# A change to a kernel

A Trainium2 kernel in raw Bass. Each change is traced through the code before it is run; then its result is given, and at the end why.

## The inputs

From the reference program:

~~~python
D_MODEL = 1024
BATCH = 1
SEQ = 512
DEPTH = 2
HEAD_DIM = 64
EPS = 1e-6
N_BRANCH = 3
CONV_WIDTH = D_MODEL
CONV_KERNEL = 31
RET_HEADS = 4
RET_QK_DIM = D_MODEL // RET_HEADS
RET_V_DIM = 2 * RET_QK_DIM
RET_CHUNK = 128
RET_THETA = 10000.0
ATTN_HEADS = D_MODEL // HEAD_DIM
ATTN_KV_HEADS = 4
ATTN_WINDOW = 128
ATTN_BLOCK = 128
ROPE_THETA = 500000.0
ROPE_DIM = HEAD_DIM // 4
IN_SPLITS = (
    2 * CONV_WIDTH,
    CONV_WIDTH,
    RET_HEADS * RET_QK_DIM,
    RET_HEADS * RET_QK_DIM,
    RET_HEADS * RET_V_DIM,
    RET_HEADS * RET_V_DIM,
    ATTN_HEADS * HEAD_DIM,
    ATTN_KV_HEADS * HEAD_DIM,
    ATTN_KV_HEADS * HEAD_DIM,
    ATTN_HEADS * HEAD_DIM,
    N_BRANCH * D_MODEL,
)
IN_WIDTH = sum(IN_SPLITS)
DEPTH_2 = 1
CHUNK = 64
GM_BLOCK = 128
GM_GROUP_DIM = 128
GM_WIDTH = D_MODEL
GM_GROUPS = GM_WIDTH // GM_GROUP_DIM
HG_DK = 128
HG_DV = 128
HG_HEADS = D_MODEL // 128
HG_KWIDTH = HG_HEADS * HG_DK
HG_WIDTH = HG_HEADS * HG_DV
HG_CHUNK = 16
def setup_inputs(seed=0):
    out = dict(first_inputs(seed))
    for name, value in second_inputs(seed + 1).items():
        if name != "x":
            out[name + "_2"] = value
    return out
def setup_inputs(seed=0):
    import zlib
    import numpy as np
    out = dict(_drawn_inputs(seed))
    spreads = {}
    factors = {'conv_b': 3.066,
     'conv_ln_g': 5.144,
     'conv_ln_b': 5.909,
     'q_norm_g': 8.0,
     'k_norm_g': 8.0,
     'attn_sink': 8.0}
    for name, (base, spread) in spreads.items():
        noise = np.random.default_rng([zlib.crc32(name.encode()), seed]).standard_normal(out[name].shape)
        drawn = base * np.exp(spread * noise) if base else spread * noise
        out[name] = __import__('jax').numpy.asarray(drawn.astype(out[name].dtype))
    for name, factor in factors.items():
        out[name] = (out[name] * factor).astype(out[name].dtype)
    return out
~~~

## The kernel

This version passes the check below. Parts that the changes do not touch are left out, as marked.

~~~python
import concourse.bass as bass
from concourse import mybir
from contextlib import ExitStack
P = 128
T = 512
PRIMED = 1
D = 1024
NT = D // P
DEPTH = 2
TAPS = 31
PAD = TAPS // 2
EARLY, EARLY_GLU, EARLY_PIECE = 4, 8, 12
# ... lines 13 to 23 left out
LAYER_GROUPS = 39
LAYER_USES = 49
GLU, QKV0, RET, RET3, ATT, ATT_OUT, CONV_GATE, CONV_OUT, RET_GATE, W_OUT = (
# ... lines 27 to 41 left out
U_A, U_B, U_C, U_VT, U_SG, U_T, U_VF, U_DT = 0, 2048, 4096, 6144, 8192, 10240, 12288, 13312
def build(nc, ins, out, xsave):
    f32, f32r, i16, i32 = mybir.dt.float32, mybir.dt.float32r, mybir.dt.int16, mybir.dt.int32
    A = mybir.ActivationFunctionType
    O = mybir.AluOpType
    AX = mybir.AxisListType.X
    ctx = ExitStack()
    with ctx:
        def sb(name, shape, dt=f32):
            return ctx.enter_context(nc.sbuf_tensor(name, shape, dt))
        raw = sb("raw", [P, 2, NT * P])
        whi = sb("whi", [P, 4, NT * P], f32r)
        wlo = sb("wlo", [P, 4, NT * P], f32r)
        hhi = sb("hhi", [P, NT, T], f32r)
        hlo = sb("hlo", [P, NT, T], f32r)
# ... lines 57 to 62 left out
        ident = sb("ident", [P, P])
        ones = sb("ones", [P, P])
# ... lines 65 to 69 left out
        sm = sb("sm", [P, 112])
        lbs = sb("lbs", [P, 40])
        U = sb("U", [P, U_SIZE])
        gem = ctx.enter_context(nc.psum_tensor("gem", [P, 4, T], f32))
        xp = ctx.enter_context(nc.psum_tensor("xp", [P, 4, T], f32))
# ... lines 75 to 83 left out
        QK, OT, ST, SG, TT, VF = (tiles(U_A, 4), tiles(U_B, 4), tiles(U_C, 4), tiles(U_SG, 4),
                                  tiles(U_T, 4), tiles(U_VF, 2))
        VT = tiles(U_VT, 4)
# ... lines 87 to 90 left out
        QR = [U[:, a:a + T] for a in (U_A + 2 * T, U_A + 3 * T, U_C, U_C + T,
# ... lines 92 to 94 left out
        PB = [[U[:, U_T:U_T + T], U[:, U_T + T:U_T + 2 * T]],
# ... lines 96 to 104 left out
        KT, VTK = tiles(11 * T, 4, P), tiles(12 * T, 4, P)
        KES, QDS = (dict(zip(SEGMENTS, [first] + [U[:, n * T:(n + 1) * T] for n in rest]))
                    for first, rest in ((KE, (14, 16, 18)), (QD, (15, 17, 19))))
        SS = tiles(20 * T, 3, P)
# ... lines 109 to 113 left out
        VG = XC = tiles(0, 8)
# ... lines 115 to 117 left out
        GB = U[:, U_T + 1024:U_T + 2048].rearrange("p (a b) -> p a b", a=NT)
        VNT = tiles(U_VF, 2)
        GW2 = tiles(U_SG + 1024, 2)
        NEGLG, NSK, DW = sm[:, 0:8], sm[:, 8:24], sm[:, 24:56]
        EPS, EPS5, ONE = sm[:, 56:57], sm[:, 57:58], sm[:, 58:59]
# ... lines 123 to 128 stand in the diff
        raw_in = [sem(f"raw_in{i}") for i in range(2)]
        hi_done, lo_done, slab_done = sem("hi_done"), sem("lo_done"), sem("slab_done")
        evac = [sem(f"evac{b}") for b in range(4)]
        const_in, x_in, x_out, tab_in, vec_in = (sem(n) for n in ("const_in", "x_in", "x_out", "tab_in", "vec_in"))
        x_first = [sem(f"x_first{i}") for i in range(4)]
        gm_in, gb_in, p_in, out_done = (sem(n) for n in ("gm_in", "gb_in", "p_in", "out_done"))
        consts, passed = sem("consts"), sem("passed")
        sq_ready, sq_added, sq_sum, ssq, rstd = (sem(n) for n in ("sq_ready", "sq_added", "sq_sum", "ssq", "rstd"))
        ln_part, ln_mean, ln_cent, ln_rest, ln_off, ln_dsq, ln_var, ln_mul, ln_out = (sem(n) for n in (
            "ln_part", "ln_mean", "ln_cent", "ln_rest", "ln_off", "ln_dsq", "ln_var", "ln_mul", "ln_out"))
# ... lines 139 to 148 stand in the diff
            "s_done", "m_ready", "p_exp", "r_ready", "p_ready0", "p_ready1"))
        t_done, t_ready, ao_done, ao_read, th_ready = (sem(n) for n in (
            "t_done", "t_ready", "ao_done", "ao_read", "th_ready"))
        csum, cmean, cssq, cvar, crstd, cn, cs = (sem(n) for n in (
            "csum", "cmean", "cssq", "cvar", "crstd", "cn", "cs"))
        lb_arg, lb_exp, lb_ready = (sem(n) for n in ("lb_arg", "lb_exp", "lb_ready"))
        f_ready, lf_ready, scan_done, gap_ready, eb_ready, gap_exp, ke_ready, qd_ready = (sem(n) for n in (
            "f_ready", "lf_ready", "scan_done", "gap_ready", "eb_ready", "gap_exp", "ke_ready", "qd_ready"))
        klev_ready, lev_ready = sem("klev_ready"), sem("lev_ready")
        hg_t, hg_tr, hg_sc, hg_sel, hg_p, hg_up, hg_inter = (sem(n) for n in (
            "hg_t", "hg_tr", "hg_sc", "hg_sel", "hg_p", "hg_up", "hg_inter"))
        hg_osq, hg_var, hg_rstd = sem("hg_osq"), sem("hg_var"), sem("hg_rstd")
        vn_ready, vn_t, vnt_ready, gm_done, gm_read = (sem(n) for n in (
            "vn_ready", "vn_t", "vnt_ready", "gm_done", "gm_read"))
        sg_used = sem("sg_used")
        block = ctx.enter_context(nc.Block())
        def apart(eng):
            eng.sem_inc(passed, 1)
        @block.sync
        def _(sp):
# ... lines 169 to 173 left out
            with sp.Fori(1, N_SLABS // 2) as g:
                for s in range(2):
                    sp.wait_ge(lo_done, g * 2 + (s - 1))
# ... lines 177 to 183 left out
        def _(pool):
            pool.memset(ones[:, :], 1.0).then_inc(consts, 1)
# ... lines 186 to 190 left out
            def low(G, k):
# ... lines 192 to 196 left out
                part.then_inc(lo_done, 1)
            def probabilities(L, t):
                c = t % 3
                pool.wait_ge(r_ready, L * 16 + t // 3 * 2 + c)
                for hf in range(2):
                    last = pool.tensor_scalar(PB[c][hf], PB[c][hf], REC[c][:, hf:hf + 1], None, O.mult)
                last.then_inc(p_ready1, 1)
# ... lines 204 to 226 left out
        def _(pe):
            pe.sem_inc(slab_done, 1)
            pe.wait_ge(consts, 1)
            def gemm(G, k, outs, first=None):
                pe.wait_ge(lo_done, G * 4 + (k + 1))
                for bank, uses, terms in outs:
                    pe.wait_ge(evac[bank], uses + PRIMED)
                    for n, (r, hi, lo) in enumerate(terms):
                        if first is not None:
                            pe.wait_ge(first[0], first[1] + (n + 1))
                        wh = whi[:, k % 4, r * P:(r + 1) * P]
                        wl = wlo[:, k % 4, r * P:(r + 1) * P]
# ... lines 239 to 241 left out
                        mm = pe.matmul(o, wl, hi, start=False, stop=(n == len(terms) - 1))
                mm.then_inc(slab_done, 1)
            def full(G, k, uses, hi, lo, n=NT, first=None, k0=0):
                gemm(G, k, [(k % 4, uses + (k - k0) // 4, [(r, hi[:, r, :], lo[:, r, :]) for r in range(n)])], first)
            def hslab(G, k, uses, first=None, k0=0):
                full(G, k, uses, hhi, hlo, first=first, k0=k0)
            def zslab(G, k, uses, first=None, n=NT, k0=0):
                full(G, k, uses, zhi, zlo, n, first, k0)
            def abreast(G, ks, uses, first, k0=0):
                for r in range(NT):
                    pe.wait_ge(h_ready, first + (r + 1))
                    for k in ks:
                        if r == 0:
                            pe.wait_ge(lo_done, G * 4 + (k + 1))
                            pe.wait_ge(evac[k % 4], uses + (k - k0) // 4 + PRIMED)
                        wh, wl = (w[:, k % 4, r * P:(r + 1) * P] for w in (whi, wlo))
# ... lines 258 to 260 left out
                        mm = pe.matmul(o, wl, hhi[:, r, :], start=False, stop=(r == NT - 1))
                        if r == NT - 1:
                            mm.then_inc(slab_done, 1)
# ... lines 264 to 266 left out
            def square_sum(n, bank):
                pe.wait_ge(sq_sum, n + 1)
                pe.matmul(xp[:, bank, :], ones[:, :], TT[:, 2, :], start=True, stop=False)
                pe.wait_ge(sq_ready, 8 * n + 8)
                pe.matmul(xp[:, bank, :], ones[:, :], TT[:, 1, :], start=False, stop=True).then_inc(ssq, 1)
            def mean_sum(n):
                pe.wait_ge(ln_part, n + 1)
                pe.matmul(xp[:, 0, :], ones[:, :], TT[:, 3, :], start=True, stop=True).then_inc(ln_mean, 1)
            def shifted_sums(n, last):
                pe.wait_ge(ln_rest, (0, None, 1, 2)[n] + 1)
                pe.matmul(xp[:, 1, :], ones[:, :], TT[:, 3, :], start=True, stop=False)
                pe.wait_ge(ln_cent, 8 * n + 8)
                pe.matmul(xp[:, 1, :], ones[:, :], last, start=False, stop=True).then_inc(ln_off, 1)
                square_sum(DEPTH + n, 2)
            def layer(L):
                g0, u0 = L * LAYER_GROUPS, L * LAYER_USES
                square_sum(L, 0)
                abreast(g0 + GLU[0], range(3), u0 + GLU[1], L * 8)
                hslab(g0 + GLU[0], 3, u0 + GLU[1])
                if L == 0:
                    pe.wait_ge(const_in, 16 * 6)
# ... lines 288 to 314 stand in the diff
                        mm = pe.matmul(xp[:, 2 + j % 2, :], QK[:, 2 + r, j * P:(j + 1) * P], QK[:, r, :],
                                       start=(r == 0), stop=(r == 1))
# ... lines 317 to 322 stand in the diff
                    for j in range(4):
                        mm = pe.matmul(xp[:, v % 2, :], VT[:, j, v * P:(v + 1) * P], ST[:, j, :],
                                       start=(j == 0), stop=(j == 3))
                    mm.then_inc(pv_done, 1)
                def gates(G, u, hd):
                    hslab(G, 0, u)
                    scores(hd, 0)
                    scores(hd, 1)
                    hslab(G, 1, u)
                    scores(hd, 2)
                    scores(hd, 3)
                    hslab(G, 2, u)
                    pv(hd, 0)
                    pv(hd, 1)
# ... lines 337 to 380 stand in the diff
                def a_turn(n):
                    pe.wait_ge(a_kn, L * 10 + n + 1)
                    pe.matmul(xp[:, 1, :], rot[:, :], NORMED[n], start=True, stop=True).then_inc(a_rot, 1)
                hslab(G + 2, 0, u + 2)
                pe.wait_ge(conv_done, L * 4 + 4)
                for v in range(2):
                    pe.wait_ge(evac[2 + v], u + 2 + PRIMED)
                    for tb in range(4):
                        mm = pe.transpose(xp[:, 2 + v, tb * P:(tb + 1) * P],
                                          VF[:, v, tb * P:(tb + 1) * P], ident[:, :])
                    mm.then_inc(vt_done, 1)
                for k in range(1, 4):
                    hslab(G + 2, k, u + 2)
# ... lines 394 to 401 left out
                G, u = g0 + ATT[0], u0 + ATT[1]
                def rows(k, a, b):
                    bank, use = (k, u) if k < 4 else (3, u + (k - 3))
                    for r in range(a, b):
                        if r == 0:
                            pe.wait_ge(lo_done, G * 4 + (k + 1))
                            pe.wait_ge(evac[bank], use + PRIMED)
                        wh, wl = (w[:, k % 4, r * P:(r + 1) * P] for w in (whi, wlo))
                        o = gem[:, bank, :]
                        pe.matmul(o, wh, hhi[:, r, :], start=(r == 0), stop=False)
                        pe.matmul(o, wh, hlo[:, r, :], start=False, stop=False)
                        mm = pe.matmul(o, wl, hhi[:, r, :], start=False, stop=(r == NT - 1))
                        if r == NT - 1:
                            mm.then_inc(slab_done, 1)
                def qk(t):
                    p, c = t // 3, t % 3
                    pr = p // 4
                    pe.wait_ge(a_rope, L * 10 + 3 + p)
                    if t == 0:
                        pe.wait_ge(evac[0], u + 1 + PRIMED)
# ... lines 422 to 428 stand in the diff
                        lo, hi = max(n - 1, 0), min(n + 2, 4)
                        for hf in range(2):
                            rows = slice(hf * 64, hf * 64 + 64)
                            mm = pe.matmul(scores_of(t, hf)[:, cols], QR[p][rows, n * P:(n + 1) * P],
                                           KA[rows, pr, lo * P:hi * P], start=True, stop=True)
                    mm.then_inc(s_done, 1)
                def turn_p(t):
# ... lines 436 to 442 left out
                    for hf in range(2):
                        if t:
                            pe.wait_ge(t_ready, L * 48 + (t - 1) * 2 + hf + 1)
                        for b in range(4 if c == 0 else 3):
                            cols = slice(b * P, (b + 1) * P)
                            mm = pe.transpose(xp[:, hf, cols], PB[c][hf][:, cols], ident[:, :])
                        mm.then_inc(t_done, 1)
                def a_pv(t):
# ... lines 451 to 455 left out
                    for n, cols in spans(c):
                        lo, hi = max(n - 1, 0), min(n + 2, 4)
                        for j in range(lo, hi):
                            at = cols.start + (j - lo) * P
                            for hf in range(2):
                                d = slice(hf * 64, hf * 64 + 64)
                                mm = pe.matmul(xp[d, 3, n * P:(n + 1) * P],
                                               VTA[:, j, pr * P + hf * 64:pr * P + hf * 64 + 64], PT[t % 2][hf][:, at:at + P],
                                               start=(j == lo), stop=(j == hi - 1))
                    mm.then_inc(ao_done, 1)
# ... lines 466 to 537 left out
            def head_products(p, G, u, cuts):
                def rows(a, b):
                    for n in range(a, b):
# ... lines 541 to 544 left out
                        wh, wl = (w[:, k, r * P:(r + 1) * P] for w in (whi, wlo))
                        pe.matmul(gem[:, k, :], wh, hhi[:, r, :], start=(r == 0), stop=False)
                        pe.matmul(gem[:, k, :], wh, hlo[:, r, :], start=False, stop=False)
                        mm = pe.matmul(gem[:, k, :], wl, hhi[:, r, :], start=False, stop=(r == NT - 1))
                        if r == NT - 1:
                            mm.then_inc(slab_done, 1)
                def score(bank, keys, queries):
                    for tb in range(4):
                        c = slice(tb * P, (tb + 1) * P)
                        mm = pe.matmul(xp[:, bank, c], keys[:, c], queries[:, c], start=True, stop=True)
# ... lines 555 to 558 left out
                for n, src in enumerate((KES[P], VFH)):
                    for tb in range(4):
                        mm = pe.transpose(xp[:, n, tb * P:(tb + 1) * P], src[:, tb * P:(tb + 1) * P], ident[:, :])
# ... lines 562 to 574 left out
                for tb in range(3):
                    mm = pe.matmul(xp[:, 2, tb * P:(tb + 1) * P], KT[:, tb, :], VTK[:, tb, :], start=True, stop=True)
# ... lines 577 to 582 left out
                for tb in range(1, 4):
                    c = slice(tb * P, (tb + 1) * P)
                    mm = pe.matmul(xp[:, 3, c], SS[:, tb - 1, :], QDS[P][:, c], start=False, stop=(tb == 3),
# ... lines 586 to 611 left out
            def spatial(i):
# ... lines 613 to 615 left out
                for tb in range(4):
                    mm = pe.matmul(xp[:, 2 + i % 2, tb * P:(tb + 1) * P], VNT[:, i % 2, tb * P:(tb + 1) * P],
                                   GW[:, i, :], start=True, stop=True)
                mm.then_inc(gm_done, 1)
            for i in range(NT):
                hslab(BLOCK_G + GM_U, i, BLOCK_U + GM_U)
                pe.wait_ge(vn_ready, i + 1)
                for tb in range(4):
                    mm = pe.transpose(xp[:, i % 2, tb * P:(tb + 1) * P], VG[:, i, tb * P:(tb + 1) * P], ident[:, :])
                mm.then_inc(vn_t, 1)
# ... lines 626 to 637 left out
            for k in range(2):
                pe.wait_ge(lo_done, Gp * 4 + (k + 1))
                pe.wait_ge(h_ready, 8 * DEPTH + 10)
                for j in range(4):
                    pe.wait_ge(evac[j], up + k + PRIMED)
                    for r in range(2):
                        wh, wl = (w[:, k, (2 * j + r) * P:(2 * j + r + 1) * P] for w in (whi, wlo))
                        o = gem[:, j, :]
                        pe.matmul(o, wh, hhi[:, 6 + r, :], start=(r == 0), stop=False)
                        pe.matmul(o, wh, hlo[:, 6 + r, :], start=False, stop=False)
                        mm = pe.matmul(o, wl, hhi[:, 6 + r, :], start=False, stop=(r == 1))
                    if j == 3:
                        mm.then_inc(slab_done, 1)
# ... lines 651 to 653 left out
            for k in range(5, 10):
                hslab(Gp, k, up + 2, k0=2)
            m0, z0 = 0, Z0 + 24
            for n in FF_GROUPS:
                with pe.Fori(0, n // 2) as it:
                    for k in range(2, 6):
                        hslab(Gp + (it + (2 + m0 // 4)), k, up + (it + (4 + m0 // 4)), k0=2)
# ... lines 661 to 665 left out
                        mean_sum(3)
                m0, z0 = m0 + 8, z0 + n
            shifted_sums(3, cv[:, 7, 0:T])
        @block.scalar
# ... lines 670 to 676 stand in the diff
                                             (dist, "dist"), (vec2, "vec2"))):
                act.dma_start(dst[:, :], ins[name]).then_inc(const_in, 16)
            act.dma_start(tab[:, :, :], ins["tab_ret"]).then_inc(tab_in, 16)
            def high(G, k, free=True):
                act.wait_ge(raw_in[k % 2], G * 32 + 16 * (k // 2 + 1))
                if free:
                    act.wait_ge(slab_done, G * 4 + (k - 3) + PRIMED)
                act.activation(whi[:, k % 4, :], raw[:, k % 2, :], A.Copy).then_inc(hi_done, 1)
            def tick(G, k):
                high(G, k + 3)
                act.wait_ge(slab_done, G * 4 + (k + 1) + PRIMED)
            def read(k, dst, func, bias=0.0, scale=1.0, bank=None):
                b = k % 4 if bank is None else bank
                act.activation(dst, gem[:, b, :], func, bias=bias, scale=scale).then_inc(evac[b], 1)
            def log_exp():
                act.preload_act_table_set("natural_log_exp_and_others")
            def inv_sqrt(dst, src, n, eps, count):
                act.activation(dst, src, A.Ln, bias=eps, scale=1.0 / n)
                act.drain()
                act.activation(dst, dst, A.Exp, scale=-0.5).then_inc(count, 1)
            def square(n, i, src):
                if i >= 3:
                    act.wait_ge(sq_added, 5 * n + (i - 2))
                act.activation(TT[:, i % 2 if i else 2, :], src, A.Square).then_inc(sq_ready, 1)
# ... lines 701 to 711 left out
            def affine(n, i, src, gcol, count=None):
                act.wait_ge(ln_mul, (0, None, 8, 16)[n] + i + 1)
                act.activation(yr[:, i, :], src, A.Identity, bias=vec2[:, gcol + NT + i:gcol + NT + i + 1],
                               scale=vec2[:, gcol + i:gcol + i + 1]).then_inc(ln_out if count is None else count, 1)
            log_exp()
            high(0, 0, False)
# ... lines 718 to 721 left out
            high(0, 1, False)
            def layer(L):
                g0, u0 = L * LAYER_GROUPS, L * LAYER_USES
                act.wait_ge(consts, 6)
                norm_root(L, EPS)
                if L == 0:
                    high(0, 2, False)
                act.preload_act_table(A.Sigmoid)
                with act.Fori(0, 4) as it:
                    for k in range(4):
                        tick(g0 + (it + GLU[0]), k)
                        if k % 2 == 0:
                            act.wait_ge(evac[k + 1], u0 + (it + GLU[1]) + PRIMED)
                            read(k, SG[:, k // 2, :], A.Sigmoid)
                log_exp()
                act.wait_ge(vec_in, L * 16 + 16)
# ... lines 738 to 759 stand in the diff
                def gates(G, hd):
                    act.wait_ge(dt_arg, L * 4 + hd + 1)
                    act.activation(DT, DT, A.Exp).then_inc(dt_ready, 1)
                    act.preload_act_table(A.Silu)
                    for k in range(4):
# ... lines 765 to 767 left out
                        tick(G, k)
                        act.wait_ge(z_ready, L * 40 + hd * 4 + PRIMED)
                        read(k, SG[:, k, :], A.Silu)
                    log_exp()
# ... lines 772 to 804 stand in the diff
                read(2, VF[:, 0, :], A.Copy)
                act.wait_ge(ovar, L * 4 + 4)
                inv_sqrt(RS, xp[:, 1, :], T, EPS, orstd)
                tick(G + 1, 3)
                read(3, VF[:, 1, :], A.Copy)
                def a_inv(n):
                    act.wait_ge(a_ssq, L * 10 + n + 1)
                    inv_sqrt(RS, xp[:, 0, :], 64, EPS, a_rs)
# ... lines 813 to 819 stand in the diff
                for k in range(1, 4):
                    tick(G + 2, k)
                    read(k, QR[k], A.Copy)
                    a_inv(k - 1)
                high(G + 3, 3)
                for k in range(3):
                    high(G + 3, k + 4)
                    a_inv(k + 3)
                act.wait_ge(z_ready, L * 40 + 16 + PRIMED)
                G, u = g0 + ATT[0], u0 + ATT[1]
                tick(G, 0)
                read(0, QR[4], A.Copy)
                def turned_p(t):
# ... lines 833 to 835 left out
                    for hf in range(2):
                        act.wait_ge(t_done, L * 48 + t * 2 + hf + 1)
                        act.activation(PT[t % 2][hf][:, 0:w], xp[:, hf, 0:w], A.Copy).then_inc(t_ready, 1)
# ... lines 839 to 848 left out
                for k in range(1, 4):
# ... lines 850 to 853 left out
                    act.wait_ge(slab_done, G * 4 + (k + 1) + PRIMED)
                    read(k, QR[4 + k], A.Copy)
                for t in range(1, 27):
# ... lines 857 to 862 left out
                    if t % 3 == 2 and t < 24:
                        act.wait_ge(slab_done, G * 4 + (4 + p + 1) + PRIMED)
                        act.activation(TH, gem[:, 3, :], A.Tanh, scale=0.5).then_inc(th_ready, 1)
# ... lines 866 to 869 left out
                    if t in (22, 23):
                        for b in ((0, 1), (2,))[t - 22]:
                            act.sem_inc(evac[b], 8)
# ... lines 873 to 877 left out
                def att_gates(it, done=0):
                    for k in range(4):
                        if k >= done:
                            high(Ga + it, k + 3)
                        act.wait_ge(slab_done, (Ga + it) * 4 + (k + 1) + PRIMED)
# ... lines 883 to 1119 left out
        def _(dve):
            tt, ts, stt = dve.tensor_tensor, dve.tensor_scalar, dve.scalar_tensor_tensor
# ... lines 1122 to 1135 left out
            def ln_tiles(n, src, make):
                def center(i):
                    stt(src(i), xp[:, 0, :], -2.0 / D, src(i), O.mult, O.add).then_inc(ln_cent, 1)
                for i in range(4):
# ... lines 1140 to 1143 left out
                    elif i > 1:
                        last = tt(TT[:, 3, :], TT[:, 3, :], src(i), O.add)
# ... lines 1146 to 1193 left out
            def layer(L):
                g0, u0 = L * LAYER_GROUPS, L * LAYER_USES
# ... lines 1196 to 1231 left out
                def conv(i, first, end):
# ... lines 1233 to 1245 left out
                    if end == TAPS:
                        dve.drain()
                        stt(cv[:, i, PAD:PAD + T], xp[:, 3, :], DW[:, TAPS:TAPS + 1], TT[:, 0, :], O.add, O.add)\
                            .then_inc(conv_done, 1)
                        dve.drain()
                def decay_arg(hd):
# ... lines 1252 to 1254 left out
                    ts(U[:, U_T:U_T + 896], dist[:, :], fwd, -1.0, O.mult, O.mult)
                    dve.drain()
                    stt(DT, dist[:, :], bwd, U[:, U_T:U_T + 896], O.mult, O.min).then_inc(dt_arg, 1)
# ... lines 1258 to 1268 left out
                    tt(x2, TT[:, 2, :], TT[:, 3, :], O.add).then_inc(roped, 1)
                def mask_scores(hd):
                    dve.wait_ge(dt_ready, L * 4 + hd + 1)
                    for j in range(4):
# ... lines 1273 to 1289 stand in the diff
                def gated(hd):
                    dve.drain()
                    dve.wait_ge(orstd, L * 4 + hd + 1)
                    for v in range(0, 4, 2):
                        for w in (v, v + 1):
                            tt(OT[:, w, :], OT[:, w, :], RS, O.mult)
                        dve.drain()
                        for w in (v, v + 1):
                            dve.tensor_copy(zhi[:, w, :], OT[:, w, :])
                        dve.drain()
                        for w in (v, v + 1):
                            tt(zlo[:, w, :], OT[:, w, :], zhi[:, w, :].bitcast(f32), O.subtract).then_inc(z_ready, 1)
                def add_out(G, u, ks=range(4)):
                    for k in ks:
                        product(G, k)
                        for j in range(2):
                            b, o = (2 * k + j) % 4, 2 * k + j
                            tt(yr[:, o, :], gem[:, b, :], yr[:, o, :], O.add).then_inc(evac[b], 1)
                G, u = g0 + QKV0[0], u0 + QKV0[1]
                dve.drain()
                dve.wait_ge(lg_ready, L + 1)
                dve.wait_ge(tab_in, L * 32 + 16)
                rope(G, u, 0)
# ... lines 1313 to 1326 stand in the diff
                    rope(G + 1, u + 1, 0)
# ... lines 1328 to 1342 stand in the diff
                ua = u0 + ATT[1]
                def square(n):
                    dve.drain()
                    if n >= 6:
# ... lines 1347 to 1350 left out
                def a_normed(n):
                    x, gcol = NORMED[n], C_KG if n < 2 else C_QG
                    dve.wait_ge(a_rs, L * 10 + n + 1)
                    stt(x, x, vec[:, gcol:gcol + 1], RS, O.mult, O.mult).then_inc(a_kn, 1)
# ... lines 1355 to 1407 left out
                def normalise(t):
# ... lines 1409 to 1418 left out
                    for hf in range(2):
                        for b, (n, cols) in enumerate(spans(0)):
                            x = PB[0][hf][:, cols]
                            last = ts(x, x, REC[0][:, hf * 2 + b:hf * 2 + b + 1], None, O.mult)
# ... lines 1423 to 1461 left out
                def sum8(get, acc):
                    tt(acc, get(0), get(1), O.add)
                    for i in range(2, NT):
                        dve.drain()
                        last = tt(acc, acc, get(i), O.add)
# ... lines 1467 to 1482 left out
                for i in range(1, NT):
                    tt(TT[:, 1 + i % 2, :], y[i], y[i], O.mult)
                    dve.drain()
                    last = tt(TT[:, 0, :], TT[:, 0, :], TT[:, 1 + i % 2, :], O.add)
# ... lines 1487 to 1568 left out
            def el_scan(hd):
# ... lines 1570 to 1572 left out
                last = chunks(BC)[:, :, CHUNK16 - 1:CHUNK16].to_broadcast([P, T // CHUNK16, CHUNK16])
# ... lines 1574 to 1585 left out
            def k_levels():
                dve.tensor_copy(DEC[16], chunks(EB)[:, :, CHUNK16 - 1])
                dve.drain()
                for w in (16, 32, 64):
# ... lines 1590 to 1593 left out
                    last = longer(KES[2 * w], KES[w], KF[w])
                last.then_inc(klev_ready, 1)
            def el_q(hd):
                dve.wait_ge(evac[2], BU + 1 + hd + PRIMED)
                tt(QD, QS, EB, O.mult).then_inc(qd_ready, 1)
                for w in (16, 32, 64):
                    dve.drain()
                    last = longer(QDS[2 * w], QDS[w], QF[w])
# ... lines 1602 to 1622 left out
            def update(p):
# ... lines 1624 to 1626 left out
                for tb in (1, 2):
                    last = stt(SS[:, tb, :], SS[:, tb - 1, :], DEC[P][:, tb:tb + 1], xp[:, 2, tb * P:(tb + 1) * P],
# ... lines 1629 to 1670 left out
            for i in range(2, NT):
                dve.drain()
                last = tt(TT[:, 3, :], TT[:, 3, :], VG[:, i, :], O.add)
# ... lines 1674 to 1715 left out
            def mixed(i):
                product(BLOCK_G + MIX_OUT + i // 4, i % 4)
                stt(XC[:, i, :], yr[:, i, :], ALPHA, gem[:, i % 4, :], O.mult, O.add).then_inc(evac[i % 4], 1)
# ... lines 1719 to 1734 left out
            for n in FF_GROUPS:
                with dve.Fori(0, n // 2) as it:
                    G, u = Gp + (it + (2 + m0 // 4)), up + (it + (4 + m0 // 4))
                    for k in (3, 5):
# ... lines 1739 to 1741 left out
                        tt(TT[:, j, :], gem[:, k % 4, :], SGB[:, j, :], O.mult).then_inc(evac[k % 4], 1)
# ... lines 1743 to 1746 left out
                def added(i):
# ... lines 1748 to 1750 left out
                    tt(y, gem[:, k % 4, :], y, O.add).then_inc(evac[k % 4], 1)
# ... lines 1752 to 1762 left out
def kernel(**inputs):
# ... lines 1764 to 1769 left out
    def put(tiles):
        slabs.append(tiles.reshape(tiles.shape[0], P, NT * P))
    heads = [8 * p + 4 * h + m for p in range(2) for m in range(4) for h in range(2)]
    perm = np.concatenate([np.arange(64 * h, 64 * h + 64) for h in heads])
    for l in range(DEPTH):
        w = _matmul_layout(a["w_in"][l])
        conv_a, conv_b, conv_gate, rq, rk, rv, rg = (w[o:o + n] for o, n in (
# ... lines 1777 to 1781 left out
        gl = w[92:116]
        for i in range(NT):
            put(conv_b[i:i + 1])
            put(conv_a[i:i + 1])
# ... lines 1786 to 1792 stand in the diff
        qkv(0)
        for h in range(HEADS):
            put(rg[4 * h:4 * h + 4])
            if h < HEADS - 1:
                qkv(h + 1)
            else:
                put(ak)
                put(av)
                put(aq[0:4])
            ret_out(h)
        put(aq[4:8])
        put(ag)
        wa = _matmul_layout(a["w_attn_out"][l][perm])
        wc = _matmul_layout(a["w_conv_out"][l])
        for i in range(0, NT, 2):
            put(gl[16 + i:18 + i])
            put(wa[i:i + 2])
        put(conv_gate)
        for i in range(NT):
            put(gl[i:i + 1])
            put(wc[i:i + 1])
        put(gl[8:16])
        put(_matmul_layout(a["w_out"][l]))
# ... lines 1816 to 1902 left out
~~~

## The check

Each version is built for the chip and then run in the instruction-level simulator with its race detector on. The run must end, and the outputs must be finite and agree with the reference within bounds. A version can fail by a data race, a semaphore race, a deadlock, NaN or inf, wrong values, a read of memory that it has not written, or a refusal by the build. The simulator fills memory that was never written with NaN and refuses most reads of bytes that still belong to an earlier tile.

## Change 1, to the kernel above

~~~diff
--- before.py
+++ after.py
@@ -123,6 +123,7 @@
         MX, DEN = sm[:, 59:63], sm[:, 63:67]
         NM, SX, RSUM, ES = ([sm[:, c:c + 4], sm[:, c + 4:c + 8]] for c in (67, 75, 83, 91))
         REC = [sm[:, c:c + 4] for c in (99, 103, 107)]
+        VS, VM = sm[:, 67:71], sm[:, 71:75]
         LB, OML, NBF, LBT = lbs[:, 0:8], lbs[:, 8:16], lbs[:, 16:24], lbs[:, 24:40]
         def sem(name):
             return ctx.enter_context(nc.semaphore(name))
@@ -139,10 +140,11 @@
         h_ready, z_ready = sem("h_ready"), sem("z_ready")
         layer_done, out_ready = sem("layer_done"), sem("out_ready")
         lg_ready, dt_arg, dt_ready, roped = sem("lg_ready"), sem("dt_arg"), sem("dt_ready"), sem("roped")
-        vt_done, vt_ready, score_done, st_ready = (sem(n) for n in ("vt_done", "vt_ready", "score_done", "st_ready"))
+        v_done, v_sums, v_ready, score_done, st_ready = (sem(n) for n in (
+            "v_done", "v_sums", "v_ready", "score_done", "st_ready"))
+        vt_done, vt_ready = sem("vt_done"), sem("vt_ready")
         pv_done, o_ready, conv_done = sem("pv_done"), sem("o_ready"), sem("conv_done")
-        osum, omean, ocent, osq, ossq, ovar, orstd = (sem(n) for n in (
-            "osum", "omean", "ocent", "osq", "ossq", "ovar", "orstd"))
+        osq, ossq, ovar, orstd = (sem(n) for n in ("osq", "ossq", "ovar", "orstd"))
         a_sq, a_ssq, a_rs, a_kn, a_rot, a_rope = (sem(n) for n in (
             "a_sq", "a_ssq", "a_rs", "a_kn", "a_rot", "a_rope"))
         s_done, m_ready, p_exp, r_ready, p_ready0, p_ready1 = (sem(n) for n in (
@@ -288,27 +290,26 @@
                 with pe.Fori(1, 4) as it:
                     for k in range(4):
                         hslab(g0 + (it + GLU[0]), k, u0 + (it + GLU[1]))
-                def qkv(G, u, hd):
-                    for k in range(4):
-                        hslab(G, k, u)
-                    for k in range(4, 8):
-                        hslab(G, k, u)
-                        if k > 4:
-                            pe.wait_ge(evac[(k - 1) % 4], u + 2 + PRIMED)
-                            turn(hd, k - 5)
-                    pe.wait_ge(evac[3], u + 2 + PRIMED)
-                    turn(hd, 3)
-                def turn(hd, v):
-                    pe.wait_ge(vt_ready, L * 18 + hd * 4 + max(v - 1, 0) + PRIMED)
-                    for tb in range(4):
-                        mm = pe.transpose(xp[:, 2 + v % 2, tb * P:(tb + 1) * P],
-                                          VF[:, v % 2, tb * P:(tb + 1) * P], ident[:, :])
-                    mm.then_inc(vt_done, 1)
+                def values(G, u):
+                    for s in range(4):
+                        pe.wait_ge(lo_done, G * 4 + (4 + s + 1))
+                        for tb in range(4):
+                            if s == 0:
+                                pe.wait_ge(evac[tb], u + 1 + PRIMED)
+                            o, c = gem[:, tb, :], slice(tb * P, (tb + 1) * P)
+                            for kt in range(2):
+                                wh, wl = (w[:, s, kt * T:(kt + 1) * T] for w in (whi, wlo))
+                                k = 2 * s + kt
+                                pe.matmul(o, hhi[:, k, c], wh, start=(k == 0), stop=False)
+                                pe.matmul(o, hhi[:, k, c], wl, start=False, stop=False)
+                                mm = pe.matmul(o, hlo[:, k, c], wh, start=False, stop=(k == NT - 1))
+                            if s == 3 and tb < 3:
+                                mm.then_inc(v_done, 1)
+                        mm.then_inc(slab_done, 1)
                 def scores(hd, j):
                     n = L * 16 + hd * 4
                     if j == 0:
                         pe.wait_ge(roped, L * 8 + hd * 2 + 2)
-                        pe.wait_ge(vt_ready, L * 18 + hd * 4 + 4 + PRIMED)
                     if j >= 2:
                         pe.wait_ge(st_ready, n + (j - 1))
                     for r in range(2):
@@ -317,6 +318,7 @@
                     mm.then_inc(score_done, 1)
                 def pv(hd, v):
                     if v == 0:
+                        pe.wait_ge(v_ready, L * 4 + hd + 1)
                         pe.wait_ge(st_ready, L * 16 + hd * 4 + 4)
                     if v >= 2:
                         pe.wait_ge(o_ready, L * 16 + hd * 4 + (v - 1))
@@ -337,44 +339,31 @@
                     hslab(G, 3, u)
                     pv(hd, 2)
                     pv(hd, 3)
-                def mean(hd):
-                    pe.wait_ge(osum, L * 4 + hd + 1)
-                    pe.matmul(xp[:, 0, :], ones[:, :], TT[:, 2, :], start=True, stop=True).then_inc(omean, 1)
                 def var(hd):
                     pe.wait_ge(ossq, L * 4 + hd + 1)
                     pe.matmul(xp[:, 1, :], ones[:, :], TT[:, 2, :], start=True, stop=True).then_inc(ovar, 1)
                 def ret_out(G, u, hd):
                     for k in range(4):
                         half(G, k, u, (z_ready, L * 40 + hd * 4 + PRIMED) if k == 0 else None)
-                qkv(g0 + QKV0[0], u0 + QKV0[1], 0)
+                for k in range(4):
+                    hslab(g0 + QKV0[0], k, u0 + QKV0[1])
+                values(g0 + QKV0[0], u0 + QKV0[1])
                 with pe.Fori(0, 3) as hd:
                     G, u = g0 + (hd * 4 + RET[0]), u0 + (hd * 5 + RET[1])
                     gates(G, u, hd)
-                    Gn, un = G + 1, u + 1
-                    hslab(Gn, 0, un)
-                    mean(hd)
-                    hslab(Gn, 1, un)
-                    hslab(Gn, 2, un)
-                    var(hd)
-                    hslab(Gn, 3, un)
-                    for k in range(4, 8):
-                        hslab(Gn, k, un)
-                        if k == 5:
-                            pe.wait_ge(conv_done, L * 4 + hd + 1)
-                        if k > 4:
-                            pe.wait_ge(evac[(k - 1) % 4], un + 2 + PRIMED)
-                            turn(hd + 1, k - 5)
-                    pe.wait_ge(evac[3], un + 2 + PRIMED)
-                    turn(hd + 1, 3)
+                    for k in range(4):
+                        hslab(G + 1, k, u + 1)
+                        if k == 2:
+                            var(hd)
+                    values(G + 1, u + 1)
                     ret_out(G + 3, u + 3, hd)
+                    pe.wait_ge(conv_done, L * 4 + hd + 1)
                 G, u = g0 + RET3[0], u0 + RET3[1]
                 gates(G, u, 3)
-                hslab(G + 1, 0, u + 1)
-                mean(3)
-                hslab(G + 1, 1, u + 1)
-                hslab(G + 1, 2, u + 1)
-                var(3)
-                hslab(G + 1, 3, u + 1)
+                for k in range(4):
+                    hslab(G + 1, k, u + 1)
+                    if k == 2:
+                        var(3)
                 def a_norm(n):
                     pe.wait_ge(a_sq, L * 10 + n + 1)
                     pe.matmul(xp[:, 0, :], blk64[:, :], RT[0], start=True, stop=True).then_inc(a_ssq, 1)
@@ -422,7 +411,7 @@
                         pe.wait_ge(evac[1], u + 1 + PRIMED)
                     elif t == 1:
                         pe.wait_ge(evac[2], u + 1 + PRIMED)
-                        pe.wait_ge(vt_ready, L * 18 + 18 + PRIMED)
+                        pe.wait_ge(vt_ready, L * 2 + 2)
                     else:
                         pe.wait_ge(p_exp, L * 24 + (t - 1))
                     for n, cols in spans(c):
@@ -670,7 +659,6 @@
         def _(act):
             for b in range(4):
                 act.sem_inc(evac[b], 1)
-            act.sem_inc(vt_ready, 1)
             act.sem_inc(hg_rstd, 1)
             act.dma_start(vec[:, :], ins["vecs"][0]).then_inc(vec_in, 16)
             for n, (dst, name) in enumerate(((ident, "ident"), (blk64, "blk64"), (rot, "rot"), (amask, "amask"),
@@ -738,22 +726,20 @@
                 act.activation(NEGLG, vec[:, C_RD:C_RD + 8], A.Exp).then_inc(lg_ready, 1)
                 if L:
                     act.wait_ge(x_out, L * 16)
-                def turned(hd, v):
-                    n = L * 18 + hd * 4 + (v + 1)
-                    act.wait_ge(vt_done, n)
-                    act.activation(VT[:, :, v * P:(v + 1) * P],
-                                   xp[:, 2 + v % 2, :].rearrange("p (a b) -> p a b", a=4), A.Copy)\
-                        .then_inc(vt_ready, 1)
                 def qk_tick(G, k):
                     tick(G, k)
                     read(k, QK[:, k, :], A.Copy, scale=(1.0 if k < 2 else 1.0 / 16))
-                def v_ticks(G, hd):
-                    for v in range(4):
-                        tick(G, 4 + v)
-                        read(4 + v, VF[:, v % 2, :], A.Copy)
-                        if v:
-                            turned(hd, v - 1)
-                    turned(hd, 3)
+                def values(G, hd):
+                    for k in range(4):
+                        high(G, 4 + k + 3)
+                    for tb in range(4):
+                        if tb < 3:
+                            act.wait_ge(v_done, L * 12 + hd * 3 + (tb + 1))
+                        else:
+                            act.wait_ge(slab_done, G * 4 + 8 + PRIMED)
+                        act.activation(VT[:, tb, :], gem[:, tb, :], A.Copy, accum_out=VS[:, tb:tb + 1])\
+                            .then_inc(evac[tb], 1)
+                    act.drain().then_inc(v_sums, 1)
                 def o_read(hd, v):
                     act.wait_ge(pv_done, L * 16 + hd * 4 + (v + 1))
                     act.activation(OT[:, v, :], xp[:, v % 2, :], A.Copy).then_inc(o_ready, 1)
@@ -772,33 +758,33 @@
                     o_read(hd, 2)
                     o_read(hd, 3)
                 def squares(hd):
+                    act.drain()
                     for v in range(4):
-                        act.wait_ge(ocent, L * 16 + hd * 4 + (v + 1))
                         act.activation(ST[:, v, :], OT[:, v, :], A.Square).then_inc(osq, 1)
                 G = g0 + QKV0[0]
                 for k in range(4):
                     qk_tick(G, k)
-                v_ticks(G, 0)
+                values(G, 0)
                 with act.Fori(0, 3) as hd:
                     G = g0 + (hd * 4 + RET[0])
                     gates(G, hd)
+                    squares(hd)
                     qk_tick(G + 1, 0)
-                    squares(hd)
                     qk_tick(G + 1, 1)
                     qk_tick(G + 1, 2)
                     act.wait_ge(ovar, L * 4 + hd + 1)
                     inv_sqrt(RS, xp[:, 1, :], T, EPS, orstd)
                     qk_tick(G + 1, 3)
-                    v_ticks(G + 1, hd + 1)
+                    values(G + 1, hd + 1)
                     for k in range(4):
                         high(G + 3, k + 3)
                 G = g0 + RET3[0]
                 gates(G, 3)
+                squares(3)
                 act.wait_ge(roped, L * 8 + 8)
                 act.dma_start(tab[:, :, :], ins["tab_att"]).then_inc(tab_in, 16)
                 tick(G + 1, 0)
                 read(0, KA[:, 0, :], A.Copy)
-                squares(3)
                 tick(G + 1, 1)
                 read(1, KA[:, 1, :], A.Copy)
                 tick(G + 1, 2)
@@ -813,7 +799,7 @@
                 tick(G + 2, 0)
                 read(0, QR[0], A.Copy)
                 for v in range(2):
-                    act.wait_ge(vt_done, L * 18 + 16 + v + 1)
+                    act.wait_ge(vt_done, L * 2 + v + 1)
                     act.activation(VTA[:, :, v * P:(v + 1) * P],
                                    xp[:, 2 + v, :].rearrange("p (a b) -> p a b", a=4), A.Copy)\
                         .then_inc(vt_ready, 1)
@@ -1273,17 +1259,20 @@
                         dve.wait_ge(score_done, L * 16 + hd * 4 + (j + 1))
                         tt(ST[:, j, :], xp[:, 2 + j % 2, :], DT[:, 384 - j * P:896 - j * P], O.mult)\
                             .then_inc(st_ready, 1)
-                def sum4(src, ready, n, count):
-                    dve.drain()
-                    dve.wait_ge(ready, n)
-                    tt(TT[:, 2, :], src[:, 0, :], src[:, 1, :], O.add)
-                    tt(TT[:, 3, :], src[:, 2, :], src[:, 3, :], O.add)
-                    dve.drain()
-                    tt(TT[:, 2, :], TT[:, 2, :], TT[:, 3, :], O.add).then_inc(count, 1)
-                def center(hd):
-                    dve.wait_ge(omean, L * 4 + hd + 1)
-                    for v in range(4):
-                        stt(OT[:, v, :], xp[:, 0, :], -1.0 / T, OT[:, v, :], O.mult, O.add).then_inc(ocent, 1)
+                def sum_squares(hd):
+                    dve.drain()
+                    dve.wait_ge(osq, L * 16 + hd * 4 + 4)
+                    tt(TT[:, 2, :], ST[:, 0, :], ST[:, 1, :], O.add)
+                    tt(TT[:, 3, :], ST[:, 2, :], ST[:, 3, :], O.add)
+                    dve.drain()
+                    tt(TT[:, 2, :], TT[:, 2, :], TT[:, 3, :], O.add).then_inc(ossq, 1)
+                def center_values(hd):
+                    dve.wait_ge(v_sums, L * 4 + hd + 1)
+                    ts(VM, VS, -1.0 / T, None, O.mult)
+                    dve.drain()
+                    for tb in range(4):
+                        last = ts(VT[:, tb, :], VT[:, tb, :], VM[:, tb:tb + 1], None, O.add)
+                    last.then_inc(v_ready, 1)
                 def gate_products(hd):
                     for v in range(4):
                         tt(OT[:, v, :], OT[:, v, :], SG[:, v, :], O.mult)
@@ -1313,14 +1302,13 @@
                 dve.drain()
                 rope(G, u, 1)
                 dve.drain()
+                center_values(0)
                 with dve.Fori(0, 3) as hd:
                     G, u = g0 + (hd * 4 + RET[0]), u0 + (hd * 5 + RET[1])
                     decay_arg(hd)
                     mask_scores(hd)
                     conv(hd + EARLY, 0, HEAD_CUT)
-                    sum4(OT, o_ready, L * 16 + hd * 4 + 4, osum)
-                    center(hd)
-                    sum4(ST, osq, L * 16 + hd * 4 + 4, ossq)
+                    sum_squares(hd)
                     gate_products(hd)
                     conv(hd + EARLY, HEAD_CUT, TAPS)
                     dve.wait_ge(ovar, L * 4 + hd + 1)
@@ -1328,15 +1316,14 @@
                     gated(hd)
                     rope(G + 1, u + 1, 1)
                     dve.drain()
+                    center_values(hd + 1)
                     add_out(G + 3, u + 3)
                     dve.drain()
                 G, u = g0 + RET3[0], u0 + RET3[1]
                 decay_arg(3)
                 mask_scores(3)
                 conv(EARLY + 3, 0, HEAD_CUT)
-                sum4(OT, o_ready, L * 16 + 16, osum)
-                center(3)
-                sum4(ST, osq, L * 16 + 16, ossq)
+                sum_squares(3)
                 gate_products(3)
                 conv(EARLY + 3, HEAD_CUT, TAPS)
                 gated(3)
@@ -1786,7 +1773,7 @@
         def qkv(h):
             put(rq[2 * h:2 * h + 2])
             put(rk[2 * h:2 * h + 2])
-            put(rv[4 * h:4 * h + 4])
+            put(rv[4 * h:4 * h + 4].transpose(2, 1, 0, 3).reshape(4, 2, P, T).transpose(0, 2, 1, 3))
         wr = a["w_ret_out"][l].reshape(HEADS, 4, P, 4, 2, P)
         def ret_out(h):
             put(wr[h].transpose(2, 1, 3, 0, 4))
~~~

### Trace

1. The diff, in order.
- `VS`, `VM` name sm columns 67:71 and 71:75, inside `NM`.
- Semaphores `v_done`, `v_sums`, `v_ready` appear; `osum`, `omean`, `ocent` go; `vt_done`, `vt_ready` stay.
- PE: `qkv` and `turn` go; `values` writes gem banks 0..3 with h stationary and weights moving. `scores` loses its `vt_ready` wait and `pv` gains `v_ready`. `mean` goes, `var` stays after k == 2, and `conv_done` is awaited after `ret_out`.
- PE `qk`: `vt_ready` constant is L*2+2. ACT: priming of `vt_ready` removed.
- ACT: `values` evacuates gem to VT with `accum_out`; `squares` follows `gates`; `vt_done` is L*2+v+1.
- DVE: `sum4` and `center` go; `sum_squares` and `center_values` come.
- Host: rv slabs relaid.

2. Host layout. `put` takes tiles [m, p, r, c] with r the contraction tile. For 4 tiles the shape is (4,128,8,128); `transpose(2,1,0,3)` gives [r,p,m,c], the reshape gives [s,kt,p,512], and the last transpose gives [s,p,kt,512]. PE reads `w[:, s, kt*T:(kt+1)*T]` with `k = 2*s+kt`. For s=3, kt=1 that is r=7, columns 512:1024. The layouts match.

3. Product. `matmul(o, hhi[:, k, c], wh)` is h-block.T @ W, [128 tokens, 512 dims], one 2 KiB bank. The terms hi·hi, hi·lo, lo·hi are the three used before. Could interleaved banks clear each other? `start` is true only at k=0 for each tb, and each tb has its own bank, so the bits of one bank are cleared once. VT[:, tb, :] then holds tokens tb*128.. by 512 dims, the form `pv` uses as `VT[:, j, v*P:...]`.

4. Slab counts. `lo_done` is awaited at G*4+5..8 for s=0..3, in slots (4+s)%4 = s. `slab_done` rises once per s, on tb=3, after all tb have read the slab. `v_done` rises for tb 0,1,2 at s=3: 3 per call, 4 calls, 12 per layer; ACT waits L*12+hd*3+tb+1. First call 1,2,3; hd=2 in layer 1 gives 19,20,21; last 22,23,24. For tb=3, ACT waits G*4+8+PRIMED, which is slab 7 done. Evac: PE waits u+1+PRIMED, supplied by the four `qk_tick` reads; ACT adds one per bank, leaving u+2 for the following `hslab`.

5. Can ACT and PE lock in `values`? ACT calls `high(G, 7..10)`. `high(G,7)` needs slab 3 done, `high(G,10)` needs slab 6 done. PE slabs 4..6 need whi filled by earlier ticks plus banks already read; slab 7 needs `high(G,7)`. None of them needs ACT to evacuate a new bank. The old code issued the same four highs, so following ticks continue at slab 11.

6. VT ownership. Does ACT overwrite VT while PE still reads it? ACT reaches `values(G+1, hd+1)` after `o_read(hd,3)`, which waited `pv_done` +4. DVE centring of VT waits `v_sums`, carried by `act.drain()` after all four activations. The Trainium skill's PSUM page says an increment on a drain does signal completion. PE `pv` waits `v_ready` L*4+hd+1: centring runs for 0 and hd+1=1..3, four per layer. VS of the next head is written only after `pv_done`, hence after DVE's `v_ready`.

7. VM. `ts(VM, VS, ...)` is followed by `dve.drain()`, then VM is read as a pointer scalar. The Vector page warns that consecutive dependent instructions can read stale scalars; here an explicit drain stands between. Sharing with `NM`: attention's use lies after the last `v_ready` on DVE, and ACT's next-layer VS write follows its own attention work, which consumes what DVE wrote there.

8. Arithmetic. The output is a token mix of V, so its mean over 512 dims is the same mix of V's row means. Subtracting sum/512 from each V row equals the old centring. `accum_out` sums the copied fp32 values along 512 elements. The mask multiplies scores before `pv`, on the contraction side, so it does not disturb the identity.

9. OT and ST. `squares(hd)` reads OT just written by the same engine; `act.drain()` precedes it. It writes ST, last read by `pv`, whose final `pv_done` was awaited in `o_read(hd,3)`. DVE `gate_products` overwrites OT after `sum_squares` waited `osq` +4, so the squares have read OT; SG was filled earlier on ACT, covered by the same wait. TT[:,2] is read by PE `var`; DVE waits `ovar` before rope, or `orstd` for head 3.

10. xp banks. Removing `vt_ready` from `scores` drops a guard on banks 2 and 3. Who reads them now? DVE `mask_scores`, whose four `st_ready` were awaited by the previous `pv`. Bank 3 also holds part of the conv sum, read by the `stt` that raises `conv_done`. PE now waits L*4+hd+1 at the end of the trip, before next `scores`. For head 0 `roped` is raised by DVE after its earlier work. At head 3, the kept wait L*4+4 precedes the VF transposes. Bank 1: `var` waits `ossq`, which follows `o_read(hd,3)`. The next `pv` into bank 1 follows `v_ready`, which follows ACT's `inv_sqrt` read.

11. Cycle around the trip. DVE does sum, products, conv, `ovar`, rope, `gated`, rope, then `center_values(hd+1)`, then `add_out`. PE `values` needs only ACT reads and weights. ACT reaches `values` after `ovar`, not after `add_out`. `ret_out` needs `z_ready`, raised in `gated` before centring. Its later banks need `add_out`, which starts once `v_sums` arrives, and ACT gives `v_sums` before `high(G+3,4)`, which needs a `ret_out` slab. For head 0, DVE centring precedes `decay_arg(0)`, while ACT gives `v_sums` before waiting `dt_arg`. No cycle is found.

12. `vt` counts. Only two transposes per layer remain: ACT waits L*2+1, L*2+2, and `qk` waits `vt_ready` L*2+2 with no priming, consistent with the removed `sem_inc`. In layer 1 these are 3, 4 and 4.

13. Head 3. `squares(3)` moves before the `roped` wait and needs nothing new. PE gives `var(3)` after slab 2, while ACT awaits `ovar` after tick 2. Order holds.

14. Weighing. No printed line yields a fault. The riskiest new access is DVE's in-place centring of VT between ACT's writes and PE's reads, closed by `act.drain().then_inc(v_sums, 1)` and `pe.wait_ge(v_ready, L * 4 + hd + 1)`; next is bank 3, closed by the moved `conv_done` wait. Left-out lines on `RT` and `KA` placement leave a residue of doubt. The version is expected to pass.

Verdict before the run: it passes the check (chance of passing: 85 in 100).

### Result

The version passed the check. It also gave the right result on a Trainium2 chip.

## Why change 1 passed

A near version failed with a data race:

~~~text
RaceCondition: Single-core race (core 0)
READ(U) without proper synchronization with prior op WRITE(U) which is Activation instruction #74, but this READ is only synchronized with Activation instructions through #71.
Prior Instruction I-10220 : ACT Activation wait:S[pv_done]>=R[Activation_tmp_10217] out=[dt.float32@U_set+3072:[[14208, 128], [1, 512]]] in=[dt.float32@xp_set:[[2048, 128], [1, 512]], 0, 1, 0] func=ActivationFunctionType.Copy  update:S[o_ready]++1
Current Instruction I-10227 : ACT Activation out=[dt.float32@U_set+5120:[[14208, 128], [1, 512]]] in=[dt.float32@U_set+3072:[[14208, 128], [1, 512]], 0, 1, 0] func=ActivationFunctionType.Square  update:S[osq]++1
~~~

From that version to this one:

~~~diff
--- before.py
+++ after.py
@@ -759,4 +759,5 @@
                     o_read(hd, 3)
                 def squares(hd):
+                    act.drain()
                     for v in range(4):
                         act.activation(ST[:, v, :], OT[:, v, :], A.Square).then_inc(osq, 1)
~~~

The easiest place to break is the ScalarE read of `OT` that the change moves. Before, `squares` waited on `ocent`, raised by DVE's `center`, which stood between the ScalarE copy into `OT` and the Square. The change removes `center` and that wait, so `o_read(hd, 3)` is now followed directly by `squares(hd)` on one engine. `act.drain()` at the top of `squares` restores the order.

The near version lacks only that line. Its message names the pair: a Copy writing U+3072, which is `OT[:, 2, :]` (2048 + 2·512), and a Square reading it into U+5120, `ST[:, 2, :]`. `OT[:, 0, :]` and `OT[:, 1, :]` were likely already ordered: `pv` for v = 2 and 3 waits `o_ready` for v = 0 and 1, and ScalarE then waits `pv_done`. Nothing returns the completion of the copies for v = 2 and 3.

The deciding rule comes from the message: issue order on one engine does not synchronize a read with an earlier write. The Trainium skill's VectorE page agrees. It reports stale same-engine reads for DVE, and for a ScalarE accumulator output used as the next op's `scale`. Its PSUM page says a drain waits for the engine to go fully idle. The near version on a chip is not run.

The trace in hindsight. Step 9 decided it: "`act.drain()` precedes it" closes exactly the pair in the near message. Step 14 ranked the centring of `VT` as riskiest and did not name this pair, though its reasons there hold. Step 2 took the input layout of `put`, and step 7 took attention's use of `NM`, from lines left out; step 11's order for `ret_out` also leaned on the unprinted `half`. The passing check and the right result on the chip settle these doubts for this version.

To carry over. When a change removes a round trip through another engine between a ScalarE write and a ScalarE read of the same tile, check that a drain or a wait on the write's completion still stands between them, tile by tile.
